# A change to a kernel

A Trainium2 kernel in raw Bass. Each change is traced through the code before it is run; then its result is given, and at the end why.

## The inputs

From the reference program:

~~~python
D_MODEL = 1024
BATCH = 1
SEQ = 256
DEPTH = 1
DA_HEADS = 4
DA_HD = 64
DA_WIDTH = DA_HEADS * 2 * DA_HD
ML_HEADS = 4
ML_HD = 128
ML_WIDTH = ML_HEADS * ML_HD
CONV_W = 4
CHUNK = 64
Q_BLOCK = 128
N_GROUPS = 4
EXPERTS_PER_GROUP = 8
TOP_K = 2
D_EXPERT = 256
EPS = 1e-6
IN_SIZES = (DA_WIDTH, DA_WIDTH, DA_WIDTH,
            2 * ML_WIDTH, ML_WIDTH, ML_WIDTH,
            2 * ML_HEADS,
            D_MODEL, D_MODEL)
N_IN = sum(IN_SIZES)
kernel_name = 'hybrid_diffattn_mlstm_hmoe_adaln'
_drawn_inputs = setup_inputs
def setup_inputs(seed: int = 0) -> dict:
    key = jax.random.key(seed)
    ks = jax.random.split(key, 32)
    L, D, G, E, F = DEPTH, D_MODEL, N_GROUPS, EXPERTS_PER_GROUP, D_EXPERT
    nrm = lambda k, shape, s: jax.random.normal(k, shape, jnp.float32) * s
    f_bias = jnp.broadcast_to(jnp.linspace(3.0, 6.0, ML_HEADS, dtype=jnp.float32), (L, ML_HEADS))
    b_if = jnp.concatenate([nrm(ks[5], (L, ML_HEADS), 0.1),
                            f_bias + nrm(ks[6], (L, ML_HEADS), 0.1)], axis=-1)
    return {
        'x': nrm(ks[0], (BATCH, SEQ, D), 1.0),
        'c': nrm(ks[1], (BATCH, D), 1.0),
        'w_ada': nrm(ks[2], (L, D, 6 * D), 0.5 * D ** -0.5),
        'b_ada': nrm(ks[3], (L, 6 * D), 0.01),
        'norm1': 1.0 + nrm(ks[4], (L, D), 0.02),
        'w_in': nrm(ks[7], (L, D, N_IN), D ** -0.5),
        'b_if': b_if,
        'conv_w': nrm(ks[8], (L, CONV_W, 2 * ML_WIDTH), CONV_W ** -0.5),
        'conv_b': nrm(ks[9], (L, 2 * ML_WIDTH), 0.01),
        'lam_q1': nrm(ks[10], (L, DA_HD), 0.1),
        'lam_k1': nrm(ks[11], (L, DA_HD), 0.1),
        'lam_q2': nrm(ks[12], (L, DA_HD), 0.1),
        'lam_k2': nrm(ks[13], (L, DA_HD), 0.1),
        'diff_norm': 1.0 + nrm(ks[14], (L, 2 * DA_HD), 0.02),
        'mlstm_norm': 1.0 + nrm(ks[15], (L, ML_HD), 0.02),
        'w_br_a': nrm(ks[16], (L, DA_WIDTH, D), DA_WIDTH ** -0.5),
        'w_br_m': nrm(ks[17], (L, ML_WIDTH, D), ML_WIDTH ** -0.5),
        'w_out': nrm(ks[18], (L, D, D), D ** -0.5),
        'norm2': 1.0 + nrm(ks[19], (L, D), 0.02),
        'w_rg': nrm(ks[20], (L, D, G), D ** -0.5),
        'b_rg': nrm(ks[21], (L, G), 0.01),
        'w_re': nrm(ks[22], (L, D, G * E), D ** -0.5),
        'b_re': nrm(ks[23], (L, G * E), 0.01),
        'w_e1': nrm(ks[24], (L, G, E, D, F), D ** -0.5),
        'w_e3': nrm(ks[25], (L, G, E, D, F), D ** -0.5),
        'w_e2': nrm(ks[26], (L, G, E, F, D), F ** -0.5),
        'norm_f': 1.0 + nrm(ks[27], (D,), 0.02),
    }
def setup_inputs(seed=0):
    import zlib
    import numpy as np
    out = dict(_drawn_inputs(seed))
    spreads = {}
    factors = {'b_ada': 4.398,
     'norm1': 6.064,
     'conv_b': 64.0,
     'lam_q1': 8.0,
     'lam_q2': 4.417,
     'diff_norm': 8.0,
     'mlstm_norm': 8.0,
     'norm2': 4.487,
     'b_rg': 8.0,
     'b_re': 8.0,
     'norm_f': 9.676}
    for name, (base, spread) in spreads.items():
        noise = np.random.default_rng([zlib.crc32(name.encode()), seed]).standard_normal(out[name].shape)
        drawn = base * np.exp(spread * noise) if base else spread * noise
        out[name] = __import__('jax').numpy.asarray(drawn.astype(out[name].dtype))
    for name, factor in factors.items():
        out[name] = (out[name] * factor).astype(out[name].dtype)
    return out
~~~

## The kernel

This version passes the check below. Parts that the changes do not touch are left out, as marked.

~~~python
from contextlib import ExitStack
import numpy as np
import concourse.bass as bass
from concourse import mybir
F32 = mybir.dt.float32
I32 = mybir.dt.int32
U32 = mybir.dt.uint32
ALU = mybir.AluOpType
ACT = mybir.ActivationFunctionType
AX = mybir.AxisListType
P = 128
D, T = 1024, 256
KD, TT = D // P, T // P
HEADS, DA_HD = 4, 64
EPS = 1e-6
G, E, F = 4, 8, 256
NE = G * E
QUAD = 4
NQ = NE // QUAD
CAP = P // QUAD
# ... lines 21 to 31 left out
def unit_list():
# ... lines 33 to 37 left out
    units += [("ada", 4096 + 256 * i) for i in range(4)]
    units += [("out", 256 * i) for i in range(4)]
# ... lines 40 to 73 stand in the diff
    out = np.zeros((P, NCONST), np.float32)
    def put(name, value):
        c0, shape = CONSTS[name]
        out[:, c0:c0 + int(np.prod(shape))] = np.broadcast_to(value, (P,) + shape).reshape(P, -1)
# ... lines 78 to 83 left out
    ali = np.where(dist >= 0, -slopes[:, None, None] * dist, NEG).transpose(1, 0, 2)
    put("alibi", np.concatenate([ali[:, :, P:], ali], axis=2))
    tri = np.where(i[None, :] >= i[:, None], 0.0, NEG)
# ... lines 87 to 96 stand in the diff
        def sb(name, shape, dt=F32):
            return ctx.enter_context(nc.sbuf_tensor(name, [P] + list(shape), dt))
# ... lines 99 to 103 left out
        xn = sb("xn", [TT, D])
        hT = sb("hT", [KD, T])
# ... lines 106 to 115 left out
        tmp = sb("tmp", [2, 512])
# ... lines 117 to 120 left out
        b_r = sb("b_r", [G + NE])
        w_r = sb("w_r", [KD, G + NE])
# ... lines 123 to 132 left out
        gt1b = att[:, 0:1024]
        gt2b = att[:, 1024:2048]
        nfb = att[:, 2048:3072]
# ... lines 136 to 142 stand in the diff
        pgate = spare[:, 256:512].rearrange("p (t e n) -> p t e n", t=TT, e=QUAD)
        ptg = spare[:, 512:1024].rearrange("p (b t n) -> p b t n", b=2, t=TT)
        grow = o[:].rearrange("p a (b n) -> p (a b) n", b=2)
# ... lines 146 to 148 left out
        junk = hT[:].rearrange("p a n -> p (a n)")
        def K(name):
            c0, shape = CONSTS[name]
            ap = const[:, c0:c0 + int(np.prod(shape))]
            if len(shape) == 2:
                return ap.rearrange("p (a b) -> p a b", a=shape[0])
            if len(shape) == 3:
                return ap.rearrange("p (a b c) -> p a b c", a=shape[0], b=shape[1])
            return ap
        ident, ones = K("ident"), K("ones")
        def col(name, i=0, n=1):
            r0 = ROWS[name][0]
            return cols[:, r0 + i:r0 + i + n]
        small_at, small = [0], {}
        def S(name, n=1):
            if name not in small:
                small[name] = (small_at[0], n)
                small_at[0] += n
            a, n = small[name]
            return sm[:, a:a + n]
        r_at, r_names = [0], {}
        def R(name, *shape):
            if name not in r_names:
                r_names[name] = (r_at[0], shape)
                r_at[0] += int(np.prod(shape))
            a, shape = r_names[name]
            ap = router[:, a:a + int(np.prod(shape))]
            if len(shape) == 2:
                return ap.rearrange("p (a b) -> p a b", a=shape[0])
            if len(shape) == 3:
                return ap.rearrange("p (a b c) -> p a b c", a=shape[0], b=shape[1])
            return ap
# ... lines 181 to 183 left out
        def pb(job):
            return bank[JOB[job] % 8]
        def full(job):
            return bank_full[JOB[job] % 8], JOB[job] // 8 + 1
        def free(job):
            return bank_free[JOB[job] % 8], JOB[job] // 8 + 1
        def filled(ins, job):
            ins.then_inc(bank_full[JOB[job] % 8], 1)
        def release(ins, job):
            ins.then_inc(bank_free[JOB[job] % 8], 1)
        x_in, const_in, const2_in, c_in, vec_in, bc_in, nf_in, gt1_in, gt2_in, wr_in, out_done = (
            sem(n) for n in ("x_in", "const_in", "const2_in", "c_in", "vec_in", "bc_in", "nf_in", "gt1_in", "gt2_in", "wr_in", "out_done"))
        landed = [sem(f"landed{i}") for i in range(RING)]
        used = sem("used")
# ... lines 198 to 204 stand in the diff
        s = {n: sem(n) for n in names}
        w_ada = t["w_ada"][0].rearrange("(k p) n -> p k n", p=P)
# ... lines 207 to 217 left out
        def _(sp):
# ... lines 219 to 224 left out
            for n, (kind, c0) in enumerate(UNITS):
                if n >= RING:
                    sp.wait_ge(*full(UNIT_JOB[n - RING]))
# ... lines 228 to 237 left out
            def load_quad(q, it):
                for u in range(QU):
                    sp.wait_ge(used, it * QU + (u - QU + 1))
# ... lines 241 to 257 left out
        def _(pool):
# ... lines 259 to 261 left out
        def _(act):
            chain = [0]
            def link(ins):
                chain[0] += 1
                ins.then_inc(act_chain, 1)
                act.wait_ge(act_chain, chain[0])
# ... lines 268 to 284 left out
            for tt in range(TT):
                act.activation(junk[:, tt * D:(tt + 1) * D], x[:, tt, :], ACT.Square,
                               accum_out=S("ms1", TT)[:, tt:tt + 1]).then_inc(s["sq"], 1)
# ... lines 288 to 308 left out
            for h in range(HEADS):
                for c in range(2):
                    act.wait_ge(s["smax"], 2 * h + c + 1)
                    act.activation(sc[:, h % 2, c, 0:P], sc[:, h % 2, c, 0:P], ACT.Exp,
                                   bias=S(f"nmx{h % 2}", 4)[:, 2 * c:2 * c + 1],
                                   accum_out=S(f"Z{h % 2}", 4)[:, 2 * c:2 * c + 1])
                    act.activation(sc[:, h % 2, c, P:384], sc[:, h % 2, c, P:384], ACT.Exp,
                                   bias=S(f"nmx{h % 2}", 4)[:, 2 * c + 1:2 * c + 2],
                                   accum_out=S(f"Z{h % 2}", 4)[:, 2 * c + 1:2 * c + 2]).then_inc(s["pexp"], 1)
# ... lines 318 to 323 left out
            for h in range(HEADS):
# ... lines 325 to 329 left out
                act.activation(wts[h][:, T:384], wts[h][:, T:384], ACT.Exp,
                               bias=S("ccol", 16)[:, 4 + h:5 + h]).then_inc(s["wexp"], 1)
# ... lines 332 to 341 left out
            for i in range(4):
                act.wait_ge(s["conv_out"], i + 1)
                pair = mqk[:, 2 * i:2 * i + 2, :].rearrange("p a n -> p (a n)")
# ... lines 345 to 351 left out
            for tt in range(TT):
                act.wait_ge(*full(f"o{tt}"))
                for h in range(HEADS):
                    ins = act.activation(o[:, tt, h * P:(h + 1) * P], pb(f"o{tt}")[:, h * P:(h + 1) * P], ACT.Square,
                                         accum_out=S("ms2", 8)[:, tt * 4 + h:tt * 4 + h + 1])
# ... lines 357 to 359 left out
            for i in range(4):
                act.wait_ge(*full(f"ga{i}"))
                release(act.activation(ga[:, 2 * i:2 * i + 2, :], pb(f"ga{i}")[:].rearrange("p (a n) -> p a n", a=2),
                                       ACT.Sigmoid), f"ga{i}")
            for h in range(HEADS):
                act.wait_ge(*free(f"num{h}"))
                for tt in range(TT):
                    ins = act.activation(tmp[:, 0, (2 * h + tt) % 4 * P:((2 * h + tt) % 4 + 1) * P],
                                         osig[:, tt, h * P:(h + 1) * P], ACT.Square,
                                         accum_out=S("ms3", 8)[:, tt * 4 + h:tt * 4 + h + 1])
# ... lines 370 to 375 left out
            for i in range(2):
                act.wait_ge(*full(f"yaT{i}"))
                release(act.activation(yT[:, 2 * i:2 * i + 2, :], pb(f"yaT{i}")[:].rearrange("p (a n) -> p a n", a=2),
                                       ACT.Identity, scale=S("dgain", 1), bias=0.0), f"yaT{i}")
            act.wait_ge(*full("num2"))
            act.wait_ge(*full("num3"))
            act.dma_start(gt2b, t["b_ada"][0, 5 * D:6 * D].partition_broadcast(P)).then_inc(gt2_in, 16)
            act.dma_start(nfb, t["norm_f"].partition_broadcast(P)).then_inc(nf_in, 16)
            for i in range(4):
                act.wait_ge(*full(f"gm{i}"))
                release(act.activation(gm2[:, 2 * i:2 * i + 2, :], pb(f"gm{i}")[:].rearrange("p (a n) -> p a n", a=2),
                                       ACT.Sigmoid), f"gm{i}")
            for i in range(2):
# ... lines 389 to 408 stand in the diff
                               bias=R("ngmax", TT)[:, tt:tt + 1],
                               accum_out=R("gsum", TT)[:, tt:tt + 1]).then_inc(s["rexp"], 1)
            act.wait_ge(s["lg_r"], 2)
            act.activation(R("e2", TT), R("dv", TT), ACT.Exp).then_inc(s["rexp"], 1)
            act.memzero(outs2[:, 0:512]).then_inc(s["o_act"], 1)
            def gather_half(b, half, count):
                act.wait_ge(s["g_full"], count)
                for j in range(4):
                    k = 4 * half + j
                    ins = act.activation(xg[:, b, k, :], bank[4][:, j * P:(j + 1) * P], ACT.Identity,
                                         bias=S("B2", KD)[:, k:k + 1], scale=S("A2", KD)[:, k:k + 1])
                ins.then_inc(s["g_evac"], 1)
            def quad(it, b):
                act.wait_ge(used, it * QU + UP_UNITS)
# ... lines 423 to 425 left out
                act.wait_ge(used, it * QU + QU)
                act.wait_ge(s["scat"], it + 1)
                act.activation(outs2[:, 0:512], bank[6][:], ACT.Copy).then_inc(s["o_act"], 1)
# ... lines 429 to 440 left out
            act.activation(S("one_k", 1), ones[:, 0:1], ACT.Copy).then_inc(s["act_end"], 1)
            for tt in range(TT):
                act.wait_ge(s["x3"], 2 * tt + 2)
                act.activation(junk[:, tt * D:(tt + 1) * D], x[:, tt, :], ACT.Square,
                               accum_out=S("ms5", TT)[:, tt:tt + 1]).then_inc(s["sq5"], 1)
# ... lines 446 to 448 left out
        def _(dve):
            chain = [0]
            def link(ins):
                chain[0] += 1
                ins.then_inc(dve_chain, 1)
                dve.wait_ge(dve_chain, chain[0])
# ... lines 455 to 460 stand in the diff
            link(dve.reciprocal(S("r1", TT), S("std1", TT)))
            for tt in range(TT):
                dve.tensor_scalar(xn[:, tt, :], x[:, tt, :], S("r1", TT)[:, tt:tt + 1], None,
                                  ALU.mult).then_inc(s["xn_r"], 1)
            dve.wait_ge(*full("vT"))
# ... lines 466 to 490 stand in the diff
            dve.wait_ge(s["mod1"], 2)
            for i in range(2, 4):
                dve.wait_ge(*full(f"xT{i}"))
# ... lines 494 to 498 left out
            dve.wait_ge(s["lexp"], 1)
            link(dve.tensor_tensor(S("nlam", 1), S("lexp", 2)[:, 1:2], S("lexp", 2)[:, 0:1], ALU.subtract))
            link(dve.tensor_scalar(S("nlam2", 1), S("nlam", 1), -LAMBDA_INIT, None, ALU.add))
            dve.wait_ge(*full("if"))
# ... lines 503 to 505 left out
            dve.wait_ge(*full("ifT"))
            release(dve.tensor_copy(grow[0:4, 0:2, :], pb("ifT")[0:4, :].rearrange("p (a n) -> p a n", a=2)), "ifT")
            dve.wait_ge(*free("ifT"))
# ... lines 509 to 511 left out
            for i in range(2):
                dve.wait_ge(*full(f"v{i}"))
                release(dve.tensor_copy(v[:, :, 256 * i:256 * i + 256],
                                        pb(f"v{i}")[:].rearrange("p (t n) -> p t n", t=2)), f"v{i}")
            dve.wait_ge(*free("v1"))
# ... lines 517 to 595 left out
            def decay(h):
                dve.wait_ge(s["wexp"], h + 1)
                job = f"ms{h}"
                dve.wait_ge(*full(job))
                release(dve.scalar_tensor_tensor(out=wts[h], in0=pb(job)[:, 0:384], scalar=P ** -0.5,
                                                 in1=wts[h], op0=ALU.mult, op1=ALU.mult), job)
            def hidden(h):
                job = f"num{h}"
                dve.wait_ge(*full(job))
# ... lines 605 to 625 left out
            dve.tensor_scalar(S("var3", 8), S("ms3", 8), 1.0 / P, EPS, ALU.mult, ALU.add).then_inc(s["var3"], 1)
            dve.wait_ge(s["std3"], 1)
            link(dve.reciprocal(S("r3", 8), S("std3", 8)))
            for tt in range(TT):
# ... lines 630 to 644 stand in the diff
                dve.wait_ge(*full(job))
                release(dve.tensor_tensor(view, pb(job)[:].rearrange("p (a n) -> p a n", a=2), view, ALU.mult), job)
            for i in range(4):
                job, view, va = f"brm{i}", gm2[:, 2 * i:2 * i + 2, :], ga[:, 2 * i:2 * i + 2, :]
                dve.wait_ge(*free(f"gm{i}"))
                dve.wait_ge(*full(job))
# ... lines 651 to 701 stand in the diff
            link(dve.tensor_copy(gi, idx[:, 0]))
            ohg = R("ohg", TT, G)
            iota8 = K("iota8")
            link(dve.tensor_tensor(ohg, iota8[:, :, 0:G], gi[:, :, 0:1].to_broadcast([P, TT, G]), ALU.is_equal))
            prod = R("prod", TT, G, E)
            e_lg = lg[:, :, G:G + NE].rearrange("p t (g e) -> p t g e", g=G)
            link(dve.tensor_tensor(prod, e_lg, ohg.unsqueeze(3).to_broadcast([P, TT, G, E]), ALU.mult))
# ... lines 709 to 714 stand in the diff
            link(dve.tensor_copy(ei, idx[:, 1]))
            oh1, oh2 = R("oh1", TT, E), R("oh2", TT, E)
# ... lines 717 to 728 left out
            w1, w2 = R("w1", TT), R("w2", TT)
# ... lines 730 to 735 left out
            NX = NE + QUAD
            gate, rank = R("gate", TT, NX), R("rank", TT, NX)
            link(dve.tensor_tensor(R("g32", TT, NE).rearrange("p t (g e) -> p t g e", g=G),
                                   ohg.unsqueeze(3).to_broadcast([P, TT, G, E]),
# ... lines 740 to 745 stand in the diff
            release(dve.reduce_max(S("cmax", 1)[0:1, :], pb("rank")[0:1, 2 * NE:3 * NE], AX.X), "rank")
            dve.wait_ge(*free("rank"))
            dve.tensor_scalar(flag[0:1, :], S("cmax", 1)[0:1, :], CAP + 0.5, None, ALU.is_gt).then_inc(s["flag_r"], 1)
            link(dve.tensor_scalar(rank[:, :, 0:NE], rank[:, :, 0:NE], -1.0, None, ALU.add))
            link(dve.tensor_scalar(rank[:, :, NE:NX], rank[:, :, 0:QUAD], -float(CAP), None, ALU.add))
            dve.memset(ptg[:, 1], 0.0).then_inc(s["pt_evac"], 1)
            dve.memset(outs2[:, 512:1024], 0.0).then_inc(s["o_dve"], 1)
            dve.memset(hid, 0.0).then_inc(s["hid_done"], 1)
            MC = 2
            def one_hot(at, base, c0):
                dve.tensor_tensor(pone[:], K("slot"), rank[:, :, at].unsqueeze(3).to_broadcast([P, TT, QUAD, CAP]),
                                  ALU.is_equal).then_inc(s["moe_chain"], 1)
# ... lines 758 to 760 left out
            def quad(q, it, b):
                dve.wait_ge(s["pt_full"], it + 1)
                one_hot(bass.ds(q * QUAD + QUAD, QUAD), it * MC, 2)
                dve.wait_ge(s["sig_r"], it + 1)
                dve.tensor_tensor(act_a, bank[5][:, 0:F], sig, ALU.mult).then_inc(s["moe_chain"], 1)
                dve.wait_ge(s["moe_chain"], it * MC + 3)
                dve.tensor_tensor(hid, bank[5][:, F:2 * F], act_a, ALU.mult).then_inc(s["hid_done"], 1)
                dve.wait_ge(s["pt_full"], it + 2)
                dve.tensor_copy(hidT.rearrange("p f n -> p (f n)"), bank[4][:, T:2 * T]).then_inc(s["hT_evac"], 1)
                dve.wait_ge(s["scat"], it + 1)
                dve.tensor_copy(ptg[:, 1 - b].rearrange("p t n -> p (t n)"), bank[4][:, 0:T]).then_inc(s["pt_evac"], 1)
                dve.wait_ge(used, it * QU + QU)
# ... lines 773 to 775 left out
            dve.tensor_copy(ptg[:, 0].rearrange("p t n -> p (t n)"), bank[4][:, 0:T]).then_inc(s["pt_evac"], 1)
# ... lines 777 to 781 left out
            with dve.If(over > 0):
                with dve.Fori(1, PASSES) as p:
                    dve.tensor_scalar(rank, rank, -float(CAP), None, ALU.add).then_inc(s["r_chain"], 1)
# ... lines 785 to 791 left out
            for tt in range(TT):
                for c in range(2):
                    n = 2 * tt + c
                    sl = slice(512 * c, 512 * c + 512)
# ... lines 796 to 798 left out
            dve.tensor_scalar(S("var5", TT), S("ms5", TT), 1.0 / D, EPS, ALU.mult, ALU.add).then_inc(s["var5"], 1)
# ... lines 800 to 806 left out
        def _(pe):
            at = [0]
            def take(job):
                n = JOB[job]
                if n >= 8:
                    pe.wait_ge(bank_free[n % 8], n // 8)
                return bank[n % 8]
            def next_unit(k):
                n = at[0]
                at[0] += 1
                pe.wait_ge(landed[n % RING], 16 * (n // RING + 1))
# ... lines 818 to 829 stand in the diff
                    for k in range(nk):
                        ins = pe.matmul(ps[:, j * T:(j + 1) * T], w[:, k, (j0 + j) * P:(j0 + j + 1) * P], src(k),
                                        start=(k == 0), stop=(k == nk - 1))
                filled(ins, job)
            def proj(job, src, w):
# ... lines 835 to 839 left out
                filled(ins, job)
            hsrc = lambda k: hT[:, k, :]
# ... lines 842 to 847 stand in the diff
            for i in range(4):
                ps = take(f"xT{i}")
                for j in range(2):
                    for tt in range(TT):
# ... lines 852 to 860 stand in the diff
            pe.wait_ge(bc_in, 96)
            ps = take("if")
# ... lines 863 to 867 left out
            for i in range(4):
                if i == 1:
                    ps = take("ifT")
                    pe.wait_ge(*free("if"))
# ... lines 872 to 879 left out
            for i in range(4):
                pe.wait_ge(*free(f"qk{i}"))
# ... lines 882 to 893 left out
            for j, row in enumerate((2, 0)):
                for tt in range(TT):
                    ins = pe.transpose(ps[:, 8 * j + 4 * tt:8 * j + 4 * tt + 4], grow[0:4, row, tt * P:(tt + 1) * P],
                                       ident[0:4, 0:4])
            filled(ins, "cols")
# ... lines 899 to 905 stand in the diff
                proj(f"mv{i}", hsrc, next_unit(8))
            po = [take("o0"), take("o1")]
            pe.wait_ge(*free("v0"))
            pe.wait_ge(*free("v1"))
# ... lines 910 to 915 left out
            def times_v(h):
                pe.wait_ge(*free(f"aT{h}"))
# ... lines 918 to 966 left out
            for i in range(2):
                ps = take(f"yaT{i}")
                pe.wait_ge(*free("o0"))
                pe.wait_ge(*free("o1"))
# ... lines 971 to 977 left out
            for i in range(2):
                ps = take(f"ymT{i}")
                pe.wait_ge(s["hn_r"], 2)
                for j in range(2):
                    for tt in range(TT):
                        h = 2 * i + j
# ... lines 984 to 991 stand in the diff
                for u in range(2):
# ... lines 993 to 1022 stand in the diff
            tri = K("tri")
            pe.matmul(ps[:, 0:NE], tri, m[:, 0, :], start=True, stop=True)
# ... lines 1025 to 1054 left out
                ins.then_inc(s["pt_full"], 1)
            def arrived(w, e, it):
# ... lines 1057 to 1077 stand in the diff
                            if c == 1 and f == 1:
                                ins.then_inc(used, 1)
# ... lines 1080 to 1087 stand in the diff
                pe.wait_ge(s["o_act"], it + 1)
                pe.wait_ge(s["o_dve"], it + 1)
                scatter(1 - b, False, False).then_inc(s["scat"], 1)
                pe.wait_ge(s["g_evac"], it * 2 + 3)
                gather(1)
                pe.wait_ge(s["g_evac"], it * 2 + 4)
# ... lines 1094 to 1102 stand in the diff
            pe.wait_ge(s["g_evac"], 2)
            turn(False)
# ... lines 1105 to 1135 left out
~~~

## The check

Each version is built for the chip and then run in the instruction-level simulator with its race detector on. The run must end, and the outputs must be finite and agree with the reference within bounds. A version can fail by a data race, a semaphore race, a deadlock, NaN or inf, wrong values, a read of memory that it has not written, or a refusal by the build. The simulator fills memory that was never written with NaN and refuses most reads of bytes that still belong to an earlier tile.

## Change 1, to the kernel above

~~~diff
--- before.py
+++ after.py
@@ -40,34 +40,32 @@
     units += [("ada", 5120 + 256 * i) for i in range(4)]
     return units
 def unit_jobs():
-    jobs = [f"ada{i // 2}" for i in range(8)]
+    jobs = ["ada0"] * 4 + ["ada1"] * 4
     jobs += [f"qk{i}" for i in range(4)] + ["v0", "v1"] + [f"ml{i}" for i in range(4)]
     jobs += ["mv0", "mv1", "mo0", "mo1"] + [f"ga{i}" for i in range(4)] + [f"gm{i}" for i in range(4)]
-    jobs += [f"ada{4 + i // 2}" for i in range(8)] + ["bra1", "bra3", "brm1", "brm3"]
-    jobs += [f"ada{8 + i // 2}" for i in range(4)] + [f"wo{i}" for i in range(4)]
-    return jobs + [f"ada{10 + i // 2}" for i in range(4)]
+    jobs += ["ada2"] * 4 + ["ada3"] * 4 + ["bra1", "bra3", "brm1", "brm3"]
+    return jobs + ["ada4"] * 4 + [f"wo{i}" for i in range(4)] + ["ada5"] * 4
 UNITS = unit_list()
 NPRE = len(UNITS)
-QUAD_UNITS = [("w1", 0), ("w1", 1), ("w3", 0), ("w3", 1), ("w1", 2), ("w1", 3), ("w3", 2), ("w3", 3),
-              ("w2", 0), ("w2", 1), ("w2", 2), ("w2", 3)]
+QUAD_UNITS = [(w, e) for w in ("w1", "w3", "w2") for e in range(QUAD)]
 UP_UNITS = 8
 QU = len(QUAD_UNITS)
 QUAD_POS = {u: i for i, u in enumerate(QUAD_UNITS)}
-JOBS = (["cT", "vT"] + [f"xT{i}" for i in range(4)] + [f"ada{i}" for i in range(4)] + ["if"]
+JOBS = (["cT", "ada0", "ada1", "vT"] + [f"xT{i}" for i in range(4)] + ["adaT0", "adaT1", "if"]
         + ["qk0", "ifT", "qk1", "qk2", "qk3"]
         + ["v0", "v1"] + [f"s{i}" for i in range(8)] + [f"ml{i}" for i in range(4)]
         + ["cols", "Mb0", "Mb1", "mv0", "mv1", "o0", "o1", "aT0", "aT1", "mo0", "aT2", "aT3", "mo1"]
         + ["ga0", "ga1", "ms0", "ms1", "ga2", "num0", "ms2", "num1", "ms3", "ga3", "num2", "num3"]
         + ["yaT0", "yaT1"] + [f"gm{i}" for i in range(4)]
-        + ["ymT0", "ymT1"] + [f"ada{i}" for i in range(4, 8)]
+        + ["ymT0", "ymT1", "ada2", "ada3", "gt1b0", "gt1b1", "adaT3"]
         + [f"bra{i}" for i in range(4)] + [f"brm{i}" for i in range(4)]
-        + ["ada8", "ada9"] + [f"wo{i}" for i in range(4)] + ["ada10", "ada11"]
-        + [f"x2T{i}" for i in range(4)] + ["lg", "rank"])
+        + ["ada4", "wo0", "adaT4", "wo1", "rb", "wo2", "x2T0", "wo3", "x2T1", "ada5", "x2T2", "x2T3", "lg",
+           "gt2b0", "gt2b1", "rank"])
 UNIT_JOB = unit_jobs()
 JOB = {n: i for i, n in enumerate(JOBS)}
 CONSTS, NCONST = {}, 0
 for _name, _shape in (("ident", (P,)), ("ones", (P,)), ("tri", (P,)), ("alibi", (HEADS, 384)), ("mask", (384,)),
-                      ("slot", (TT, QUAD, CAP)), ("iota8", (TT, 8)), ("sel", (HEADS, P))):
+                      ("slot", (TT, QUAD, CAP)), ("iota8", (TT, 8))):
     CONSTS[_name] = (NCONST, _shape)
     NCONST += int(np.prod(_shape))
 def constants():
@@ -87,10 +85,6 @@
     put("mask", np.concatenate([tri, np.zeros((P, P)), tri], axis=1))
     put("slot", np.arange(CAP)[None, None, None, :])
     put("iota8", np.arange(8)[None, None, :])
-    sel = np.zeros((P, HEADS, P))
-    for h in range(HEADS):
-        sel[h, h] = 1.0
-    put("sel", sel)
     return out
 def build(nc, t, out):
     with ExitStack() as ctx:
@@ -136,7 +130,8 @@
         yT = qkT
         sig, act_a, hid = tmp[:, 0, 0:F], tmp[:, 0, F:2 * F], tmp[:, 1, 0:F]
         hidT = WT[:].rearrange("p b n -> p (b n)")[:, 0:2 * P].rearrange("p (f n) -> p f n", f=2)
-        scratch = sb("scratch", [P])
+        arow = sb("arow", [2, 256])
+        rbias = sb("rbias", [G + NE])
         lamv = tmp[:, 0, 0:4 * DA_HD].rearrange("p (a n) -> p a n", a=4)
         spare = const[:, CONSTS["alibi"][0]:CONSTS["alibi"][0] + 1024]
         pone = spare[:, 0:256].rearrange("p (t e n) -> p t e n", t=TT, e=QUAD)
@@ -198,7 +193,7 @@
         dve_chain, act_chain = sem("dve_chain"), sem("act_chain")
         names = ["sq", "var", "std", "xn_r", "cols_r", "mod1", "gates", "gexp", "gln", "grows", "conv_out", "mqk_r",
                  "smax", "pexp", "a_r", "emn", "warg", "wexp", "pv", "h_sq", "var2", "std2", "hn_r", "var3", "std3",
-                 "mod2", "merged", "lexp", "lam_e", "x2", "sq2", "var4", "std4", "x2n", "lg_r",
+                 "arow_r", "mod2", "wr_r", "merged", "lexp", "lam_e", "x2", "sq2", "var4", "std4", "x2n", "xT_r", "lg_r",
                  "rexp", "mask_r", "flag_r", "pads", "x3", "sq5", "var5", "std5", "y_out",
                  "g_full", "g_evac", "pg_ready", "pt_full", "pt_evac", "sig_r", "hid_done", "hT_evac",
                  "o_act", "o_dve", "scat", "act_end", "dve_end", "moe_chain", "y_full", "r_chain"]
@@ -389,20 +384,20 @@
                 act.wait_ge(*full(f"ymT{i}"))
                 release(act.activation(yT[:, 4 + 2 * i:6 + 2 * i, :], pb(f"ymT{i}")[:].rearrange("p (a n) -> p a n", a=2),
                                        ACT.Identity, scale=col("mlstm_norm"), bias=0.0), f"ymT{i}")
-            act.wait_ge(s["x2"], 4)
-            for tt in range(TT):
-                act.activation(junk[:, tt * D:(tt + 1) * D], x[:, tt, :], ACT.Square,
-                               accum_out=S("ms4", TT)[:, tt:tt + 1]).then_inc(s["sq2"], 1)
+            for i in range(4):
+                act.wait_ge(s["x2"], i + 1)
+                for tt in range(TT):
+                    ins = act.activation(tmp[:, 1, 0:256], x[:, tt, 256 * i:256 * i + 256], ACT.Square,
+                                         accum_out=S("ms4", 8)[:, 2 * i + tt:2 * i + tt + 1])
+                    if i < 3 or tt == 0:
+                        link(ins)
+                if i == 3:
+                    ins.then_inc(s["sq2"], 1)
+                act.wait_ge(*full(f"x2T{i}"))
+                release(act.activation(hT[:, 2 * i:2 * i + 2, :], pb(f"x2T{i}")[:].rearrange("p (a n) -> p a n", a=2),
+                                       ACT.Copy), f"x2T{i}")
             act.wait_ge(s["var4"], 1)
             act.activation(S("std4", TT), S("var4", TT), ACT.Sqrt).then_inc(s["std4"], 1)
-            act.wait_ge(s["sq2"], 2)
-            for i in range(2):
-                act.wait_ge(*full(f"x2T{i}"))
-                for j in range(2):
-                    k = 2 * i + j
-                    ins = act.activation(hT[:, k, :], pb(f"x2T{i}")[:, j * T:(j + 1) * T], ACT.Identity,
-                                         bias=S("B2", KD)[:, k:k + 1], scale=S("A2", KD)[:, k:k + 1])
-                release(ins, f"x2T{i}")
             act.wait_ge(s["lg_r"], 1)
             for tt in range(TT):
                 act.activation(R("gexp", TT, G)[:, tt, :], R("lg", TT, 36)[:, tt, 0:G], ACT.Exp,
@@ -455,6 +450,24 @@
             def own(ins, name, n):
                 ins.then_inc(s[name], 1)
                 dve.wait_ge(s[name], n)
+            def rows(i):
+                dve.wait_ge(*full(f"ada{i}"))
+                if i >= 2:
+                    last = {2: "adaT0", 3: "adaT1", 4: "gt1b1", 5: "adaT3"}[i]
+                    dve.wait_ge(*full(last))
+                release(dve.tensor_copy(arow[:, i % 2, :], pb(f"ada{i}")[:, 0:256]), f"ada{i}")
+            def columns(dst, i):
+                dve.wait_ge(*full(f"adaT{i}"))
+                turned = pb(f"adaT{i}")[:, 0:256].rearrange("p (j u r) -> p u j r", j=2, u=4)[:, :, :, 0]
+                release(dve.tensor_tensor(dst.rearrange("p (u j) -> p u j", u=4), turned,
+                                          col("b_ada", 8 * i, 8).rearrange("p (u j) -> p u j", u=4), ALU.add),
+                        f"adaT{i}")
+                dve.wait_ge(*free(f"adaT{i}"))
+            def spread(dst, g):
+                for i in range(2):
+                    job, sl = f"gt{g}b{i}", slice(512 * i, 512 * i + 512)
+                    dve.wait_ge(*full(job))
+                    release(dve.tensor_tensor(dst[:, sl], pb(job)[:], dst[:, sl], ALU.add), job)
             dve.wait_ge(s["sq"], 2)
             dve.tensor_scalar(S("var1", TT), S("ms1", TT), 1.0 / D, EPS, ALU.mult, ALU.add).then_inc(s["var"], 1)
             dve.wait_ge(s["std"], 1)
@@ -466,25 +479,16 @@
             release(dve.tensor_copy(cols[:], pb("vT")[:, 0:NROWS]), "vT")
             dve.wait_ge(*free("vT"))
             dve.tensor_scalar(S("dgain", 1), col("diff_norm"), 1.0 - LAMBDA_INIT, None, ALU.mult).then_inc(s["cols_r"], 1)
+            rows(0)
+            rows(1)
             dve.wait_ge(bc_in, 96)
             for i in range(2):
                 ins = dve.tensor_tensor_reduce(lamv[:, 2 * i, :], lamv[:, 2 * i, :], lamv[:, 2 * i + 1, :], 1.0, 0.0,
                                                ALU.mult, ALU.add, S("ldot", 2)[:, i:i + 1])
             ins.then_inc(s["lam_e"], 1)
-            def columns(dst, job, i0):
-                dve.wait_ge(*full(job))
-                for j in range(4):
-                    ins = dve.tensor_tensor_reduce(scratch[:], pb(job)[:, j * P:(j + 1) * P], ident, 1.0, 0.0,
-                                                   ALU.mult, ALU.add, dst[:, i0 + j:i0 + j + 1])
-                    if j == 3:
-                        release(ins, job)
-                        dve.wait_ge(*free(job))
-                    else:
-                        link(ins)
             m1 = S("m1", 16)
-            for i in range(4):
-                columns(m1, f"ada{i}", 4 * i)
-            link(dve.tensor_tensor(m1, m1, col("b_ada", 0, 16), ALU.add))
+            columns(m1[:, 0:8], 0)
+            columns(m1[:, 8:16], 1)
             dve.tensor_copy(S("B1", KD), m1[:, 0:8]).then_inc(s["mod1"], 1)
             dve.scalar_tensor_tensor(out=S("A1", KD), in0=m1[:, 8:16], scalar=1.0, in1=col("norm1", 0, 8),
                                      op0=ALU.add, op1=ALU.mult).then_inc(s["mod1"], 1)
@@ -630,15 +634,13 @@
                 view = osig[:, tt, :].rearrange("p (h n) -> p h n", h=4)
                 dve.tensor_tensor(view, view, S("r3", 8)[:, 4 * tt:4 * tt + 4].unsqueeze(2).to_broadcast([P, 4, P]),
                                   ALU.mult).then_inc(s["hn_r"], 1)
+            rows(2)
+            rows(3)
             dve.wait_ge(gt1_in, 16)
-            for i in range(2):
-                job, sl = f"ada{4 + i}", slice(512 * i, 512 * i + 512)
-                dve.wait_ge(*full(job))
-                release(dve.tensor_tensor(gt1b[:, sl], pb(job)[:], gt1b[:, sl], ALU.add), job)
-            B2 = S("B2", KD)
-            for i in range(2):
-                columns(B2, f"ada{6 + i}", 4 * i)
-            dve.tensor_tensor(B2, B2, col("b_ada", 24, 8), ALU.add).then_inc(s["mod2"], 1)
+            spread(gt1b, 1)
+            B2, A2 = S("B2", KD), S("A2", KD)
+            columns(B2, 3)
+            dve.tensor_copy(S("B2_r", KD), B2).then_inc(s["mod2"], 1)
             for i in range(4):
                 job, view = f"bra{i}", ga[:, 2 * i:2 * i + 2, :]
                 dve.wait_ge(*free(f"ga{i}"))
@@ -651,51 +653,50 @@
                 release(dve.tensor_tensor(view, pb(job)[:].rearrange("p (a n) -> p a n", a=2), view, ALU.mult), job)
                 dve.wait_ge(*free(job))
                 dve.tensor_tensor(va, va, view, ALU.add).then_inc(s["merged"], 1)
-            A2 = S("A2", KD)
-            for i in range(2):
-                columns(A2, f"ada{8 + i}", 4 * i)
-            link(dve.tensor_tensor(A2, A2, col("b_ada", 32, 8), ALU.add))
-            own(dve.scalar_tensor_tensor(out=A2, in0=A2, scalar=1.0, in1=col("norm2", 0, 8),
-                                         op0=ALU.add, op1=ALU.mult), "mod2", 2)
-            for i in range(4):
+            def residual(i):
                 dve.wait_ge(*full(f"wo{i}"))
+                if i >= 1:
+                    dve.wait_ge(s["x2"], i)
                 g = gt1b[:, 256 * i:256 * i + 256].unsqueeze(1).to_broadcast([P, TT, 256])
                 tv = tmp[:, 0, :].rearrange("p (t n) -> p t n", t=2)
                 release(dve.tensor_tensor(tv, pb(f"wo{i}")[:].rearrange("p (t n) -> p t n", t=2), g, ALU.mult), f"wo{i}")
                 dve.wait_ge(*free(f"wo{i}"))
                 xv = x[:, :, 256 * i:256 * i + 256]
                 own(dve.tensor_tensor(xv, xv, tv, ALU.add), "x2", i + 1)
-            dve.wait_ge(gt2_in, 16)
-            for i in range(2):
-                job, sl = f"ada{10 + i}", slice(512 * i, 512 * i + 512)
-                dve.wait_ge(*full(job))
-                release(dve.tensor_tensor(gt2b[:, sl], pb(job)[:], gt2b[:, sl], ALU.add), job)
-            dve.wait_ge(s["sq2"], 2)
-            dve.tensor_scalar(S("var4", TT), S("ms4", TT), 1.0 / D, EPS, ALU.mult, ALU.add).then_inc(s["var4"], 1)
+            rows(4)
+            residual(0)
+            columns(A2, 4)
+            own(dve.scalar_tensor_tensor(out=A2, in0=A2, scalar=1.0, in1=col("norm2", 0, 8),
+                                         op0=ALU.add, op1=ALU.mult), "mod2", 2)
+            residual(1)
+            dve.wait_ge(wr_in, 64)
+            dve.wait_ge(*full("rb"))
+            release(dve.tensor_tensor(rbias[:], pb("rb")[:, 0:G + NE], b_r[:], ALU.add), "rb")
+            dve.wait_ge(*free("rb"))
+            for k in range(KD):
+                dve.tensor_scalar(w_r[:, k, :], w_r[:, k, :], A2[:, k:k + 1], None, ALU.mult).then_inc(s["wr_r"], 1)
+            residual(2)
+            residual(3)
+            dve.wait_ge(s["sq2"], 1)
+            link(dve.tensor_reduce(S("ms4s", TT), S("ms4", 8).rearrange("p (i t) -> p t i", t=TT), AX.X, ALU.add))
+            dve.tensor_scalar(S("var4", TT), S("ms4s", TT), 1.0 / D, EPS, ALU.mult, ALU.add).then_inc(s["var4"], 1)
             dve.wait_ge(s["std4"], 1)
             link(dve.reciprocal(S("r4", TT), S("std4", TT)))
+            lg, g8 = R("lg", TT, 36), R("g8", TT, 8)
+            link(dve.memset(g8, -3.0e38))
+            dve.wait_ge(*full("lg"))
+            release(dve.tensor_tensor(lg, pb("lg")[:, 0:72].rearrange("p (t n) -> p t n", t=2),
+                                      S("r4", TT).unsqueeze(2).to_broadcast([P, TT, 36]), ALU.mult), "lg")
+            dve.wait_ge(*free("lg"))
+            link(dve.tensor_tensor(lg, lg, rbias[:].unsqueeze(1).to_broadcast([P, TT, 36]), ALU.add))
+            link(dve.tensor_copy(g8[:, :, 0:G], lg[:, :, 0:G]))
+            g_top, e_top, esel = R("g_top", TT, 8), R("e_top", TT, 8), R("esel", TT, 8)
+            for tt in range(TT):
+                link(dve.max(g_top[:, tt, :], g8[:, tt, :]))
+            dve.tensor_scalar(R("ngmax", TT).unsqueeze(2), g_top[:, :, 0:1], -1.0, None, ALU.mult).then_inc(s["lg_r"], 1)
             for tt in range(TT):
                 dve.tensor_scalar(xn[:, tt, :], x[:, tt, :], S("r4", TT)[:, tt:tt + 1], None,
                                   ALU.mult).then_inc(s["x2n"], 1)
-            for i in range(2, 4):
-                dve.wait_ge(*full(f"x2T{i}"))
-                for j in range(2):
-                    k = 2 * i + j
-                    ins = dve.tensor_scalar(hT[:, k, :], pb(f"x2T{i}")[:, j * T:(j + 1) * T], S("A2", KD)[:, k:k + 1],
-                                            S("B2", KD)[:, k:k + 1], ALU.mult, ALU.add)
-                release(ins, f"x2T{i}")
-            lg, g8 = R("lg", TT, 36), R("g8", TT, 8)
-            link(dve.memset(g8, -3.0e38))
-            dve.wait_ge(wr_in, 64)
-            dve.wait_ge(*full("lg"))
-            release(dve.tensor_tensor(lg, pb("lg")[:, 0:72].rearrange("p (t n) -> p t n", t=2),
-                                      b_r[:].unsqueeze(1).to_broadcast([P, TT, 36]), ALU.add), "lg")
-            dve.wait_ge(*free("lg"))
-            link(dve.tensor_copy(g8[:, :, 0:G], lg[:, :, 0:G]))
-            g_top, e_top, esel = R("g_top", TT, 8), R("e_top", TT, 8), R("esel", TT, 8)
-            for tt in range(TT):
-                link(dve.max(g_top[:, tt, :], g8[:, tt, :]))
-            dve.tensor_scalar(R("ngmax", TT).unsqueeze(2), g_top[:, :, 0:1], -1.0, None, ALU.mult).then_inc(s["lg_r"], 1)
             for tt in range(TT):
                 link(dve.max_index(idx[:, 0, tt, :], g_top[:, tt, :], g8[:, tt, :]))
             gi, ei = R("gi", TT, 8), R("ei", TT, 8)
@@ -709,6 +710,7 @@
             link(dve.tensor_reduce(esel, prod.rearrange("p t g e -> p t e g"), AX.X, ALU.add))
             for tt in range(TT):
                 link(dve.max(e_top[:, tt, :], esel[:, tt, :]))
+            rows(5)
             own(dve.tensor_tensor(R("dv", TT).unsqueeze(2), e_top[:, :, 1:2], e_top[:, :, 0:1], ALU.subtract), "lg_r", 2)
             for tt in range(TT):
                 link(dve.max_index(idx[:, 1, tt, :], e_top[:, tt, :], esel[:, tt, :]))
@@ -740,6 +742,8 @@
                                    we.unsqueeze(2).to_broadcast([P, TT, G, E]), ALU.mult))
             link(dve.tensor_copy(gate[:, :, 0:NE], R("g32", TT, NE)))
             link(dve.tensor_copy(gate[:, :, NE:NX], gate[:, :, 0:QUAD]))
+            dve.wait_ge(gt2_in, 16)
+            spread(gt2b, 2)
             dve.wait_ge(*full("rank"))
             link(dve.scalar_tensor_tensor(out=rank[:, :, 0:NE], in0=pb("rank")[:, 0:2 * NE].rearrange("p (t n) -> p t n", t=2),
                                           scalar=1.0, in1=mask, op0=ALU.add, op1=ALU.mult))
@@ -818,12 +822,27 @@
                 return unit(n, k)
             def ada(i):
                 ps = take(f"ada{i}")
-                for u in range(2):
-                    w = next_unit(8)
-                    for k in range(KD):
-                        ins = pe.matmul(ps[:, u * 256:(u + 1) * 256], S("cs", 8)[:, k:k + 1].to_broadcast([P, P]),
-                                        w[:, k, :], start=(k == 0), stop=(k == KD - 1))
+                w = [next_unit(8) for _ in range(4)]
+                for k in range(KD):
+                    for u in range(4):
+                        ins = pe.matmul(ps[32 * u:32 * u + 32, 0:256], S("cs", 8)[:, k:k + 1].to_broadcast([P, 32]),
+                                        w[u][:, k, :], start=(k == 0), stop=(k == KD - 1), tile_position=(0, 32 * u))
                 filled(ins, f"ada{i}")
+            def ada_turn(i):
+                ps = take(f"adaT{i}")
+                pe.wait_ge(*free(f"ada{i}"))
+                for j in range(2):
+                    ins = pe.transpose(ps[:, j * P:(j + 1) * P], arow[:, i % 2, j * P:(j + 1) * P], ident)
+                filled(ins, f"adaT{i}")
+            def ada_spread(i, g):
+                for half in range(2):
+                    ps = take(f"gt{g}b{half}")
+                    pe.wait_ge(*free(f"ada{i}"))
+                    for j in range(2):
+                        u = 2 * half + j
+                        ins = pe.matmul(ps[:, j * 256:(j + 1) * 256], ident[:, 32 * u:32 * u + 1].to_broadcast([P, P]),
+                                        arow[:, i % 2, :], start=True, stop=True)
+                    filled(ins, f"gt{g}b{half}")
             def proj_T(job, src, w, j0=0, nk=KD):
                 ps = take(job)
                 for j in range(2):
@@ -842,6 +861,9 @@
             pe.wait_ge(const_in, 16)
             pe.wait_ge(c_in, 16)
             filled(pe.transpose(take("cT")[:, 0:8], vrows[0:8, :], ident[0:8, 0:8]), "cT")
+            pe.wait_ge(*free("cT"))
+            ada(0)
+            ada(1)
             pe.wait_ge(vec_in, 112)
             filled(pe.transpose(take("vT")[:, 0:NROWS], vrows[0:NROWS, :], ident[0:NROWS, 0:NROWS]), "vT")
             pe.wait_ge(s["xn_r"], 2)
@@ -852,9 +874,8 @@
                         k = 2 * i + j
                         ins = pe.transpose(ps[:, j * T + tt * P:j * T + (tt + 1) * P], xn[:, tt, k * P:(k + 1) * P], ident)
                 filled(ins, f"xT{i}")
-            pe.wait_ge(*free("cT"))
-            for i in range(4):
-                ada(i)
+            ada_turn(0)
+            ada_turn(1)
             for i in range(3):
                 pe.wait_ge(*free(f"xT{i}"))
             pe.wait_ge(*free("xT3"))
@@ -899,7 +920,7 @@
             for i in range(2):
                 ps = take(f"Mb{i}")
                 for j in range(2):
-                    ins = pe.matmul(ps[:, j * T:(j + 1) * T], K("sel")[0:4, 2 * i + j, :], grow[0:4, 3, :],
+                    ins = pe.matmul(ps[:, j * T:(j + 1) * T], ident[0:4, 2 * i + j:2 * i + j + 1].to_broadcast([4, P]), grow[0:4, 3, :],
                                     start=True, stop=True)
                 filled(ins, f"Mb{i}")
             for i in range(2):
@@ -984,8 +1005,10 @@
                         ins = pe.transpose(ps[:, j * T + tt * P:j * T + (tt + 1) * P], osig[:, tt, h * P:(h + 1) * P],
                                            ident)
                 filled(ins, f"ymT{i}")
-            for i in range(4, 8):
-                ada(i)
+            ada(2)
+            ada(3)
+            ada_spread(2, 1)
+            ada_turn(3)
             for name, y0 in (("a", 0), ("m", 4)):
                 pe.wait_ge(*free(f"y{name}T0"))
                 pe.wait_ge(*free(f"y{name}T1"))
@@ -993,30 +1016,45 @@
                     w = next_unit(4)
                     for i in range(2):
                         proj_T(f"br{name}{2 * u + i}", lambda k: yT[:, y0 + k, :], w, 2 * i, 4)
-            for i in range(8, 10):
-                ada(i)
+            ada(4)
             pe.wait_ge(s["merged"], 4)
-            for i in range(4):
+            def out_proj(i):
                 proj(f"wo{i}", lambda k: ga[:, k, :], next_unit(8))
-            for i in range(10, 12):
-                ada(i)
-            pe.wait_ge(s["x2n"], 2)
-            for i in range(4):
+            def turn_x(i):
                 ps = take(f"x2T{i}")
+                pe.wait_ge(s["x2"], i + 1)
                 for j in range(2):
                     for tt in range(TT):
                         k = 2 * i + j
-                        ins = pe.transpose(ps[:, j * T + tt * P:j * T + (tt + 1) * P], xn[:, tt, k * P:(k + 1) * P], ident)
+                        ins = pe.transpose(ps[:, j * T + tt * P:j * T + (tt + 1) * P], x[:, tt, k * P:(k + 1) * P], ident)
                 filled(ins, f"x2T{i}")
+            out_proj(0)
+            ada_turn(4)
+            out_proj(1)
+            ps = take("rb")
+            pe.wait_ge(wr_in, 64)
+            pe.wait_ge(s["mod2"], 1)
+            for k in range(KD):
+                ins = pe.matmul(ps[:, 0:G + NE], S("B2", KD)[:, k:k + 1].to_broadcast([P, P]), w_r[:, k, :],
+                                start=(k == 0), stop=(k == KD - 1))
+            filled(ins, "rb")
+            out_proj(2)
+            turn_x(0)
+            out_proj(3)
+            turn_x(1)
+            ada(5)
+            turn_x(2)
+            turn_x(3)
             for i in range(4):
                 pe.wait_ge(*free(f"x2T{i}"))
-            pe.wait_ge(wr_in, 64)
+            pe.wait_ge(s["wr_r"], KD)
             ps = take("lg")
             for tt in range(TT):
                 for k in range(KD):
                     ins = pe.matmul(ps[:, tt * 36:(tt + 1) * 36], hT[:, k, tt * P:(tt + 1) * P], w_r[:, k, :],
                                     start=(k == 0), stop=(k == KD - 1))
             filled(ins, "lg")
+            ada_spread(5, 2)
             ps = take("rank")
             pe.wait_ge(s["mask_r"], 1)
             m = R("mask", TT, NE)
@@ -1057,21 +1095,21 @@
                 n = NPRE + QUAD_POS[(w, e)]
                 pe.wait_ge(landed[n % RING], it * 16 + 16 * (n // RING + 1))
                 return unit(n, 2 if w == "w2" else 8)
-            def up(pair, it, b):
+            def up(it, b):
                 for m_, w in enumerate(("w1", "w3")):
-                    wt = {e: arrived(w, e, it) for e in pair}
+                    wt = [arrived(w, e, it) for e in range(QUAD)]
                     for k in range(KD):
-                        for e in pair:
+                        for e in range(QUAD):
                             ins = pe.matmul(bank[5][e * CAP:(e + 1) * CAP, m_ * F:(m_ + 1) * F],
                                             xg[:, b, k, e * CAP:(e + 1) * CAP], wt[e][:, k, :],
                                             start=(k == 0), stop=(k == KD - 1), tile_position=(0, e * CAP))
                             if k == KD - 1:
                                 ins.then_inc(used, 1)
-            def down(pair, it):
-                wt = {e: arrived("w2", e, it) for e in pair}
+            def down(it):
+                wt = [arrived("w2", e, it) for e in range(QUAD)]
                 for c in range(2):
                     for f in range(2):
-                        for e in pair:
+                        for e in range(QUAD):
                             ins = pe.matmul(bank[6 + c][e * CAP:(e + 1) * CAP, :], hidT[:, f, e * CAP:(e + 1) * CAP],
                                             wt[e][:, f, 512 * c:512 * c + 512], start=(f == 0), stop=(f == 1),
                                             tile_position=(0, e * CAP))
@@ -1080,8 +1118,7 @@
             def quad(it, b):
                 pe.wait_ge(s["g_evac"], it * 2 + 2)
                 pe.wait_ge(s["hid_done"], it + 1)
-                up((0, 1), it, b)
-                up((2, 3), it, b)
+                up(it, b)
                 pe.wait_ge(s["pg_ready"], it + 2)
                 pe.wait_ge(s["pt_evac"], it + 2)
                 gather(0)
@@ -1094,9 +1131,9 @@
                 pe.wait_ge(s["hid_done"], it + 2)
                 turn(True)
                 pe.wait_ge(s["hT_evac"], it + 1)
-                down((0, 1), it)
-                down((2, 3), it)
+                down(it)
             pe.wait_ge(s["pg_ready"], 1)
+            pe.wait_ge(s["x2n"], 2)
             gather(0)
             pe.wait_ge(s["g_evac"], 1)
             gather(1)
~~~

### Trace

1. The diff, hunk by hunk.
 - `unit_jobs`: four units per `ada` job. `QUAD_UNITS` is now ordered w1, w3, w2.
 - `JOBS`: 92 entries, so bank numbers move after `ymT1`.
 - `CONSTS`: `sel` goes.
 - `scratch` becomes `arow` and `rbias`. Semaphores `arow_r`, `wr_r`, `xT_r` are added.
 - ACT: squares go in 256-column pieces into `tmp[:, 1]`, and all four `x2T` jobs are copied raw into `hT`.
 - DVE: `rows`, `columns`, `spread`, `residual`. `w_r` is scaled by `A2`, `rbias` is formed, and `lg` is scaled by `r4`. `xn` is written later, and `rows(5)` and `spread(gt2b, 2)` are placed late.
 - PE: column-tiled `ada`, then `ada_turn`, `ada_spread`, `rb`, `turn_x`, the `ident` operand in `Mb`, four-expert `up`/`down`, and a moved `x2n` wait.

2. Do the numbers in `JOBS` match the order of takes? They run cT 0, ada0 1, ada1 2, vT 3, xT 4-7, adaT0 8, adaT1 9, if 10, unchanged to ymT1 62. Then ada2 63, ada3 64, gt1b 65-66, adaT3 67, bra 68-71, brm 72-75, ada4 76, wo0 77, adaT4 78, wo1 79, rb 80, wo2 81, x2T0 82, wo3 83, x2T1 84, ada5 85, x2T2 86, x2T3 87, lg 88, gt2b 89-90, rank 91. The printed PE calls take them in that sequence, and `take` waits for each predecessor in its bank.

3. Is the ada product laid out as its readers expect? Unit u writes `ps[32*u:32*u+32, 0:256]` with `[P, 32]` weights at tile `(0, 32u)`, so partition and column tile agree. Four groups are open in one bank, but each in its own quadrant. The Trainium skill's PSUM page makes `first_mm` clear bank × written quadrants, so no group clears another. All 128 rows are written before `rows` copies them.

4. Columns: transpose j puts `arow[32u+r, j*128+p]` at `ps[p, j*128+32u+r]`. `"p (j u r) -> p u j r"` with r = 0 gives feature 256u+128j+p, column 2u+j, matching `"(u j)"` in the destination. `b_ada` offsets 0, 8, 24, 32 are the old ones. Spread: `ident[:, 32*u:32*u+1]` selects row 32u, and half 1 holds u = 2, 3, landing at columns 512 to 1023. The second `start=True` in that bank clears only bits, and the first piece needs no more accumulation.

5. Can `arow` be overwritten early? Slot 0: ada0, read by adaT0; `rows(2)` waits full adaT0. It is then read by gt1b0 and gt1b1; `rows(4)` waits gt1b1. Slot 1: `rows(3)` waits adaT1, and `rows(5)` waits adaT3. Readers wait `free(ada{i})`, incremented by the copy itself. Both directions are closed.

6. Start-up. PE waits free cT, needs eight units and then does vT. DVE waits vT before `rows(0)`, and PE reaches `ada_turn(0)` after xT, which needs only `xn_r`, issued before DVE's vT wait. Unit n of the ring waits the job of unit n-RING. The RING value is left out, but one landing per slot per quad implies at least 12. A job of four then needs no later unit. The lines that form `cs` on ACT are left out too.

7. Middle. PE: ada4, merged 4, wo0, adaT4, wo1, rb, wo2, x2T0, wo3, x2T1, ada5, x2T2, x2T3. DVE: rows4, residual0, columns4, residual1, rb, scaling, residual2, residual3. adaT4 needs rows4, rb needs mod2 1, x2T0 needs x2 1, x2T1 needs x2 2 and ada4 free, and x2T3 needs x2 4 after wo3. ACT takes x2 i+1, then x2T i. No cycle appears.

8. Late end: DVE waits lg before `rows(5)`. PE issues lg before `ada_spread(5, 2)`, which waits free ada5; DVE reaches `rows(5)` after lg without needing gt2b. `spread(gt2b, 2)` precedes the rank wait, as on PE. rank waits `mask_r`, whose increment is left out; it must precede DVE's rank wait as before.

9. Is `w_r` scaled while rb reads it? DVE waits `full("rb")` first, and PE's lg waits `wr_r` 8. B2 is ordered by `columns`' free wait and then mod2, and A2 by `own`. Algebra: r4·x·(A2·W) + (b_r + B2·W) equals the modulated logits. `rbias` is awaited by free rb, and `lg` is awaited before the in-place add.

10. Squares: seven are linked, and the eighth (i=3, tt=1) carries `sq2`. DVE waits 1 and reduces `"p (i t) -> p t i"`, matching index 2i+tt. `tmp[:, 1]` overlaps `hid`, but `dve.memset(hid, 0.0)` comes after `sq2`. `tmp[:, 0]`, used by residual, is apart. ACT writes `hT` only after `full(x2T i)`, behind every earlier PE read.

11. Does `spread(gt1b, 1)` leave a read unordered? Its two ops have no DVE wait, but `columns(B2, 3)` follows and waits on a later Vector instruction's completion, well before `residual(0)`; the Vector queue is strict FIFO.

12. `xn` is written after lg_r. PE's first gather waits `x2n` 2. ACT's gather still applies A2 and B2, and `hT` is no gather operand, so raw `hT` is harmless.

13. Handover of PSUM to the experts: banks 4-7 last hold x2T1, ada5, x2T2, x2T3. All are waited free, ada5 inside `ada_spread`. Banks 0-3 hold lg, gt2b0, gt2b1, rank. The scatter waits `o_dve`, whose memset follows free rank on DVE. An initial zeroing of those banks, if any, is in left-out lines.

14. Expert loop: `used` rises w1 0-3, w3 0-3, w2 0-3, the new `QUAD_UNITS` order, so `used >= it*12+8` means all up products are done, and load u of the next quad waits for its own slot's unit. The interleaved groups again sit in separate quadrants.

15. `Mb`: `ident[0:4, h]` broadcast equals the old `sel[:, h]`. Space per partition: const -2048, scratch -512, arow +2048, rbias +144, net -368 bytes. `sm` gains 16 columns (ms4 +6, ms4s 2, B2_r 8); its size is left out. No printed line uses `scratch` or `sel` any more.

16. Weighing: no printed line gives a fault. The riskiest new access is the in-place scaling of `w_r` beside the rb matmul, closed by `dve.wait_ge(*full("rb"))` and `pe.wait_ge(s["wr_r"], KD)`. The remaining risk is the unseen `sm` width and the unseen users of moved banks. The forecast is a pass.

Verdict before the run: it passes the check (chance of passing: 80 in 100).

### Result

The version passed the check.

## Why change 1 passed

A near version deadlocked:

~~~text
DeadlockException: Deadlock detected!
simulate(): machine quiescent with 26 timeline(s) still parked — deadlock:
  core 0 I-1231: parked on SemWait { wait: SyncWait { sync_type: semaphore, id: 103, ant_name: Some("bank_full3"), wait_mode: sem_ge_imm, wait_value: Some(12), wait_reg: None }, receive_overhead_ns: 7 }
  core 0 I-2550: parked on SemWait { wait: SyncWait { sync_type: semaphore, id: 113, ant_name: Some("bank_free5"), wait_mode: sem_ge_imm, wait_value: Some(11), wait_reg: None }, receive_overhead_ns: 29 }
[cut]
~~~

From that version to this one:

~~~diff
--- before.py
+++ after.py
@@ -711,4 +711,5 @@
             for tt in range(TT):
                 link(dve.max(e_top[:, tt, :], esel[:, tt, :]))
+            rows(5)
             own(dve.tensor_tensor(R("dv", TT).unsqueeze(2), e_top[:, :, 1:2], e_top[:, :, 0:1], ALU.subtract), "lg_r", 2)
             for tt in range(TT):
@@ -742,4 +743,6 @@
             link(dve.tensor_copy(gate[:, :, 0:NE], R("g32", TT, NE)))
             link(dve.tensor_copy(gate[:, :, NE:NX], gate[:, :, 0:QUAD]))
+            dve.wait_ge(gt2_in, 16)
+            spread(gt2b, 2)
             dve.wait_ge(*full("rank"))
             link(dve.scalar_tensor_tensor(out=rank[:, :, 0:NE], in0=pb("rank")[:, 0:2 * NE].rearrange("p (t n) -> p t n", t=2),
@@ -750,7 +753,4 @@
             link(dve.tensor_scalar(rank[:, :, 0:NE], rank[:, :, 0:NE], -1.0, None, ALU.add))
             link(dve.tensor_scalar(rank[:, :, NE:NX], rank[:, :, 0:QUAD], -float(CAP), None, ALU.add))
-            rows(5)
-            dve.wait_ge(gt2_in, 16)
-            spread(gt2b, 2)
             dve.memset(ptg[:, 1], 0.0).then_inc(s["pt_evac"], 1)
             dve.memset(outs2[:, 512:1024], 0.0).then_inc(s["o_dve"], 1)
~~~

The easiest place to break is the end of the router, where PE and DVE must take `lg`, `gt2b0`, `gt2b1` and `rank` in compatible orders. PE issues `lg`, then `ada_spread(5, 2)`, which contains `pe.wait_ge(*free(f"ada{i}"))`, and only then fills `rank`. The release of `ada5` is the copy in `rows(5)` on DVE. The rule comes from the code: an engine obeys its waits in program order, so `rows(5)` must stand before `dve.wait_ge(*full("rank"))`.

In this version it does. It follows `full("lg")`, which PE signals before the spread. `spread(gt2b, 2)` also precedes the rank wait, matching PE's order.

The near version kept both calls after the rank work. `rank` is job 91, bank 3, round 12, which is the first parked wait: `bank_full3` at 12. `ada5` is job 85, bank 5, round 11, which is the second: `bank_free5` at 11. DVE waited for a product that PE had not issued, and PE waited for a copy that DVE had not reached. The message gives semaphores and values, not source lines, but both map exactly onto these two waits. The three differing hunks only move these calls, so they account for the cycle.

The trace in hindsight. The forecast was right. Step 8 decided it: it puts `rows(5)` after `lg` but free of any `gt2b` need, and `spread(gt2b, 2)` ahead of the rank wait. Step 16 named the `w_r` scaling as riskiest instead; the near run shows that the deadlock order was at least as exposed.

One false statement, in step 1: "bank numbers move after `ymT1`". Early jobs move too: `vT` goes from job 1 to 3, `xT0` from 2 to 4. Step 2 lists the new numbers rightly.

Steps 6, 8, 13 and 15 leaned on left-out lines: `cs` and RING, `mask_r`, the first zeroing, the `sm` width. The pass settles these for the simulator; a chip was not run.

To carry over. When a product or its evacuation is moved among bank jobs, list each engine's waits and releases in program order, and check that no engine waits for a later job before the release that the other engine needs to reach it.
